# A change to a kernel

A Trainium2 kernel in raw Bass. Each change is traced through the code before it is run; then its result is given, and at the end why.

## The inputs

From the reference program:

~~~python
D_MODEL = 1024
BATCH = 1
SEQ = 256
DEPTH = 1
GRID_W = 64
CTX_LEN = 256
CONV_WIDTH = D_MODEL // 2
RET_HEADS = 4
RET_HEAD_DIM = (D_MODEL - CONV_WIDTH) // RET_HEADS
RET_WIDTH = RET_HEADS * RET_HEAD_DIM
MIX_WIDTH = CONV_WIDTH + RET_WIDTH
RET_CHUNK = 128
ROPE_BASE = 10000.0
N_EXPERTS = 16
EC_CAPACITY_FACTOR = 2
D_EXPERT = 2 * D_MODEL
RMS_EPS = 1e-6
GN_EPS = 1e-6
SPLITS = (CONV_WIDTH, CONV_WIDTH, CONV_WIDTH, RET_WIDTH, RET_WIDTH, RET_WIDTH, RET_WIDTH)
IN_COLS = sum(SPLITS)
SPLIT_IDX = tuple(int(s) for s in np.cumsum(SPLITS)[:-1])
CHUNK = 64
SSM_INNER = 1024
SSM_HEAD_DIM = 64
SSM_HEADS = SSM_INNER // SSM_HEAD_DIM
SSM_GROUPS = 2
SSM_STATE = 128
SSM_CONV = 4
SSM_CONV_DIM = SSM_INNER + 2 * SSM_GROUPS * SSM_STATE
LRU_WIDTH = 1024
LRU_BLOCKS = 16
LRU_BLOCK = LRU_WIDTH // LRU_BLOCKS
LRU_CONV = 4
LRU_C = 8.0
FFN_DIM = 3072
FFN_CONV = 3
N_BRANCHES = 2
N_IN = SSM_INNER + SSM_CONV_DIM + SSM_HEADS + 2 * LRU_WIDTH + N_BRANCHES * D_MODEL
def setup_inputs(seed=0):
    out = dict(first_inputs(seed))
    for name, value in second_inputs(seed + 1).items():
        if name != "x":
            out[name + "_2"] = value
    for name, value in third_inputs(seed + 2).items():
        if name != "x":
            out[name + "_3"] = value
    return out
def setup_inputs(seed=0):
    import zlib
    import numpy as np
    out = dict(_drawn_inputs(seed))
    spreads = {}
    factors = {'ssm_conv_b_2': 2.713,
     'lru_br_2': 8.0,
     'lru_bi_2': 8.0,
     'gate_b_2': 8.0,
     'ffn_conv_b_2': 3.191,
     'norm_gain_3': 5.452,
     'final_gain_3': 2.838,
     'rel_bias_3': 4.76,
     'gla_b_up_3': 5.438,
     'gla_norm_gain_3': 8.0,
     'swa_sinks_3': 8.0}
    for name, (base, spread) in spreads.items():
        noise = np.random.default_rng([zlib.crc32(name.encode()), seed]).standard_normal(out[name].shape)
        drawn = base * np.exp(spread * noise) if base else spread * noise
        out[name] = __import__('jax').numpy.asarray(drawn.astype(out[name].dtype))
    for name, factor in factors.items():
        out[name] = (out[name] * factor).astype(out[name].dtype)
    return out
~~~

## The kernel

This version passes the check below. Parts that the changes do not touch are left out, as marked.

~~~python
import math
from contextlib import ExitStack
from collections import namedtuple
import numpy as np
import concourse.bass as bass
from concourse import mybir
from concourse.alu_op_type import AluOpType as ALU
F32 = mybir.dt.float32
U32 = mybir.dt.uint32
ACT = mybir.ActivationFunctionType
AXX = mybir.AxisListType.X
P = 128
SEQ = 256
DM = 1024
KT = DM // P
TT = SEQ // P
EPS = 1e-6
# ... lines 18 to 30 left out
UNITS = 4
# ... lines 32 to 59 left out
    return out, at
P_AT, P_COLS = offsets(PARAMS)
# ... lines 62 to 82 stand in the diff
        last = nc.vector.scalar_tensor_tensor(out=out[:, s:SEQ], in0=src[:, 0:SEQ - s], scalar=w[:, taps - 1 - s:taps - s],
                                              in1=out[:, s:SEQ], op0=ALU.mult, op1=ALU.add)
# ... lines 85 to 87 left out
def spread(ap, axis, n):
    a = ap.unsqueeze(axis)
    shape = list(a.shape)
    shape[axis] = n
    return a.broadcast_to(shape)
def program(nc, d, out):
    ctx = ExitStack()
    with ctx:
        def sb(name, shape, dt=F32):
            return ctx.enter_context(nc.sbuf_tensor(name, shape, dt))
        s = namedtuple("Semaphores", SEMS)(*[ctx.enter_context(nc.semaphore(n)) for n in SEMS])
        ring_loaded = [ctx.enter_context(nc.semaphore(f"ring_loaded{i}")) for i in range(RING)]
        B = [ctx.enter_context(nc.psum_tensor(f"bank{i}", [P, 512], F32)) for i in range(8)]
# ... lines 101 to 104 left out
        X = sb("x_resid", [P, KT, SEQ])
        H = sb("h_normed", [P, KT, SEQ])
        SQ = sb("squares", [P, KT, SEQ])
        RS = sb("rstd", [P, 2, SEQ])
        U = sb("work", [P, 80 * SEQ])
        ones = sb("ones", [P, P])
        sm = sb("small", [P, 1024])
        idx_u = sb("topk_index", [EXPERTS, CAP], U32)
        def par(name, a=None, b=None):
            at, n = P_AT[name]
            return params[:, at + (0 if a is None else a):at + (n if b is None else b)]
# ... lines 116 to 118 left out
        def tiles(a, n):
            return U[:, a * SEQ:(a + n) * SEQ]
        def tiles3(a, n):
            return tiles(a, n).rearrange("p (n t) -> p n t", t=SEQ)
        def small(at, n):
            return sm[:, at:at + n]
        ident = con("ident")
        flat = lambda ap: ap[:, :, :].rearrange("p k t -> p (k t)")
# ... lines 127 to 132 left out
        MOD = small(256, 96).rearrange("p (n s) -> p n s", s=2)
        A1 = small(352, 16).rearrange("p (s k) -> p s k", s=2)
        A2 = small(368, 8)
        G1P = small(376, 8)
        G2P = small(384, 8)
# ... lines 138 to 144 left out
        SLOT_GATE = small(476, 16)
        VAL = small(492, 32)
# ... lines 147 to 152 stand in the diff
        LAMC = small(846, 8)
        LAMT = small(854, 8)
# ... lines 155 to 158 left out
        CTXR, HC = tiles3(0, 8), tiles3(8, 8)
        KQ = tiles3(16, 8)
        VX = tiles(24, 4).rearrange("p (t c) -> p t c", t=TT)
        KC = tiles(28, 4).rearrange("p (t h c) -> p t h c", t=TT, h=HEADS1)
        VC = tiles(32, 4).rearrange("p (t c) -> p t c", t=TT)
        G_, B_, C_, XI_ = tiles3(36, 4), tiles3(40, 4), tiles3(44, 4), tiles3(48, 4)
# ... lines 165 to 174 left out
        MIX, MO = tiles3(8, 8), tiles3(28, 8)
# ... lines 176 to 186 left out
        FO = tiles3(60, 8)
# ... lines 188 to 194 left out
        SEG = tiles(71, 3).rearrange("p (b l) -> p b l", b=2)
        LMASK = tiles3(74, 2)
# ... lines 197 to 200 left out
        PA, PB, MO2 = tiles3(29, 8), tiles3(21, 8), tiles3(13, 8)
        UP, FV = tiles3(0, 48), tiles3(48, FT)
        DO = tiles3(0, 8)
        PU2 = 44
        MID2 = 35
        L_LRU, L_SSM, L_OUT2, L_UP, L_DOWN, L_EVEN, L_OE, L_ODD, L_OO = (
            sum(D2_LAYERS[:n]) for n in range(1, len(D2_LAYERS)))
# ... lines 208 to 235 stand in the diff
            for k in range(KT):
# ... lines 237 to 294 left out
                unit2(L_SSM + n, YA)
# ... lines 296 to 305 stand in the diff
                for kg in range(3):
                    unit = L_DOWN + 3 * n + kg
# ... lines 308 to 312 left out
                    if block_ends(unit):
# ... lines 314 to 320 stand in the diff
                n = 0
                for j in range(ROUND):
                    unit = first + j
                    if block_ends(unit):
                        act.wait_ge(s.ring_used, r * RING + (d2_block(unit) + 1))
                    else:
                        n += 1
                        act.wait_ge(s.dense_mm, r * (ROUND - RING) + (mids + n))
# ... lines 329 to 345 stand in the diff
            fn(NEGA, par("a_log"), ACT.Exp).then_inc(s.a_exp, 1)
            soft(par("lru_lam"), LAMT).then_inc(s.lam_soft, 1)
            act.wait_ge(s.xbc_conv, 1)
# ... lines 349 to 351 left out
            for k in range(KT):
                act.wait_ge(s.ri_mm, k + 1)
                bank = B[4 + k % 4]
# ... lines 355 to 384 left out
            fn(flat(RS), flat(RS), ACT.Sqrt).then_inc(s.ya_rstd, 1)
            for n in range(4, 8):
                copy2(L_LRU + n, PB[:, n, :])
# ... lines 388 to 400 stand in the diff
                fn(tiles(48 + 8 * c, 8), tiles(48 + 8 * c, 8), ACT.Gelu_apprx_tanh).then_inc(s.ffn_gelu, 1)
            act.wait_ge(s.f_ready, 3)
# ... lines 403 to 415 stand in the diff
                return conv_taps(dve, nc, link, tiles(out_t, 1), tiles(src_t, 1), w, par(b, n, n + 1), 4)
            for n in range(12):
                last = conv(n, 53 + n, n, "ssm_conv_w", "ssm_conv_b")
            last.then_inc(s.xbc_conv, 1)
# ... lines 420 to 516 left out
            dve.wait_ge(s.g_sig, 1)
            dve.wait_ge(s.dense_sb, PU2 + L_SSM)
            link(v.tensor_tensor(PB, PB, GATE[:, 8:16, :], ALU.mult))
            dve.wait_ge(s.dense_sb, PU2 + L_OUT2)
# ... lines 521 to 530 stand in the diff
                    dve.wait_ge(s.dense_sb, r * ROUND + (PU2 + L_UP + 2 * j + 2))
# ... lines 532 to 534 left out
                    for n, (o, src) in enumerate(((conved, gate), (gate, value))):
# ... lines 536 to 542 left out
                        for shift in (1, 2):
                            dve.wait_ge(s.conv_step, r * 48 + (step + shift))
                            v.scalar_tensor_tensor(out=o[:, shift:SEQ], in0=src[:, 0:SEQ - shift], scalar=w(2 - shift),
                                                   in1=o[:, shift:SEQ], op0=ALU.mult, op1=ALU.add).then_inc(s.conv_step, 1)
            values = tiles(0, 48).rearrange("p (n a t) -> p n a t", a=2, t=SEQ)[:, :, 0, :]
            for c in range(3):
                dve.wait_ge(s.ffn_gelu, c + 1)
# ... lines 550 to 557 stand in the diff
        BV = tiles(22, 1).rearrange("p (t c) -> p t c", t=TT)
        LSG, SOFT, CUM = tiles3(23, 2), tiles3(25, 2), tiles3(27, 2)
# ... lines 560 to 565 left out
        GO, GR = tiles3(50, 4), tiles3(23, 4)
# ... lines 567 to 573 stand in the diff
        def bias_block(kind):
            toep = d["toep"]
            return [bass.AP(toep.tensor, kind * AH * P * TPITCH + first + P - 1,
                            [[TPITCH - 1, P], [P * TPITCH, AH], [1, n]]) for first, n in ((P, P), (0, 2 * P))]
        def side_block3(pool):
# ... lines 579 to 597 stand in the diff
                last = mm(B[4][:, n * SEQ:(n + 1) * SEQ], up[0:16, n * P:(n + 1) * P], DOWNR[0:16, :])
# ... lines 599 to 631 left out
            def attention(kind, q_of, k_of, v_of, heads_of_tile):
                base = AH * kind
                for h in range(AH):
                    if h >= 4:
                        pe.wait_ge(s.lg_sb, base + h - 3)
                    q, k, bank = q_of(h), k_of(h), B[4 + h % 4]
# ... lines 638 to 660 left out
                      lambda h, t: BV[:, t, 64 * (h // 4):64 * (h // 4) + 64], [(n, n + 4) for n in range(4)])
# ... lines 662 to 686 stand in the diff
                copy3(L_EVEN + n, AV[:, :, (n - 18) * P:(n - 17) * P], True)
            copy3(L_EVEN + 22, BV, True)
# ... lines 689 to 709 left out
            def attention(kind):
# ... lines 711 to 713 left out
                fn(tiles(56, 12), tiles(56, 12), ACT.Exp).then_inc(s.lg_exp, 1)
                for h in range(AH):
# ... lines 716 to 726 stand in the diff
                copy3(L_ODD + n, CV[:, :, (n - 18) * P:(n - 17) * P], True)
# ... lines 728 to 741 stand in the diff
            last.then_inc(s.gl_in, 1)
# ... lines 743 to 825 left out
            attention(0, float(64) ** -0.5)
# ... lines 827 to 845 stand in the diff
            def load(block_no, src, wait=True):
                if wait and block_no >= RING:
                    sp.wait_ge(s.ring_used, block_no - RING + 1)
# ... lines 849 to 860 left out
            with sp.Fori(0, EXPERTS) as e:
                for b in range(EXP_BLOCKS):
                    sp.wait_ge(s.ring_used, e * EXP_BLOCKS + (EXP_BLOCK0 + b - RING + 1))
                    if b < 4:
                        src = gate[:, bass.ds(e * KT + 2 * b, 2), :]
                    elif b < 8:
                        src = up[:, bass.ds(e * KT + 2 * (b - 4), 2), :]
                    else:
                        src = down[bass.ds(e, 1), b - 8].rearrange("e p j n -> p (e j) n")
                    slot = (EXP_BLOCK0 + b) % RING
                    sp.dma_start(ring[:, slot, :].rearrange("p (a n) -> p a n", a=src.shape[1]),
                                 src).then_inc(ring_loaded[slot], 16)
            with sp.Fori(0, D2_BLOCKS // RING) as r:
                for b in range(RING):
                    sp.wait_ge(s.ring_used, r * RING + (D2_BLOCK0 + b - RING + 1))
# ... lines 876 to 890 stand in the diff
            def mm(o, lhsT, rhs, start=True, stop=True):
# ... lines 892 to 915 stand in the diff
            for i in range(2 * AH):
                if i >= 2:
                    pe.wait_ge(s.toep_sb, i - 1)
# ... lines 919 to 924 left out
            for r in range(3):
# ... lines 926 to 938 left out
                    pe.wait_ge(s.mod_ready, r)
# ... lines 940 to 959 stand in the diff
            pe.wait_ge(s.qk_rot, 4)
            pe.wait_ge(s.dense_sb, 16)
# ... lines 962 to 975 left out
            for h in range(HEADS1):
                pe.wait_ge(s.sd_ready, h + 1)
                bank = B[SCORE_BANK[h]][:, 0:SEQ]
# ... lines 979 to 989 left out
            for i in range(8):
                pu, unit = 36 + i, 28 + i
                pe.wait_ge(s.dense_sb, pu - 3)
                blk, sub = D1_BLOCK0 + unit // UNITS, unit % UNITS
# ... lines 994 to 1005 stand in the diff
            for n in range(4):
# ... lines 1007 to 1030 left out
            with pe.Fori(0, EXPERTS) as e:
# ... lines 1032 to 1065 left out
                last.then_inc(s.acc_done, 1)
            for q in range(4):
# ... lines 1068 to 1075 stand in the diff
            def link(ins):
                steps[0] += 1
                ins.then_inc(s.act_step, 1)
                act.wait_ge(s.act_step, steps[0])
            units_done = [0]
            def unit_done(block_no, ends):
                if ends:
                    act.wait_ge(s.ring_used, block_no + 1)
                else:
                    units_done[0] += 1
# ... lines 1086 to 1096 stand in the diff
            act.dma_start(X[:, :, :], d["x"]).then_inc(s.x_in, 16)
            act.dma_start(lru_w[:, :, :, :], d["lru_w"]).then_inc(s.lru_in, 16)
            act.wait_ge(s.params_in, 16)
# ... lines 1100 to 1103 left out
            fn(LT, LT, ACT.Ln, bias=1.0).then_inc(s.decay_soft, 1)
            for i in range(2 * AH):
# ... lines 1106 to 1122 stand in the diff
            for h in range(HEADS1):
                fn(QFB[:, h, :], con("row1"), ACT.Exp, scale=LG[:, h:h + 1])
# ... lines 1125 to 1131 left out
            for pu, (unit, a, tokens_out) in enumerate(DENSE1):
                unit_done(D1_BLOCK0 + unit // UNITS, block_ends(unit, a))
                src, scale, i = B[pu % 4][:, 0:SEQ], 1.0, unit % 4
                if tokens_out:
                    src = src.rearrange("p (t c) -> p t c", t=TT)
                if unit < 4:
                    dst, scale = (KQ[:, i, :] if a == "x" else KC[:, :, i, :]), float(P) ** -0.5
                elif unit < 8:
                    dst = (VX if a == "x" else VC)[:, :, i * P:(i + 1) * P]
                else:
                    dst = (KQ[:, 4 + i, :], G_[:, i, :], B_[:, i, :], C_[:, i, :], XI_[:, i, :])[unit // 4 - 2]
# ... lines 1143 to 1151 left out
            act.wait_ge(s.yc_ready, 1)
            fn(tiles(16, 4), tiles(20, 4), ACT.Square).then_inc(s.ysq_ready, 1)
            act.wait_ge(s.yvar_ready, 1)
# ... lines 1155 to 1167 stand in the diff
                act.wait_ge(s.ht_tr, n + 1)
                fn(HT[:, n // 2, (n % 2) * 512:(n % 2 + 1) * 512], B[n][:], ACT.Copy).then_inc(s.ht_sb, 1)
# ... lines 1170 to 1172 left out
            with act.Fori(0, EXPERTS) as e:
                act.wait_ge(s.ring_used, e * EXP_BLOCKS + (EXP_BLOCK0 + 4))
                fn(SG, B[0][:], ACT.Silu).then_inc(s.silu_sb, 1)
                act.wait_ge(s.hid_tr, e + 1)
                fn(HIDT, B[0][:], ACT.Copy).then_inc(s.hidt_sb, 1)
                act.wait_ge(s.ring_used, e * EXP_BLOCKS + (EXP_BLOCK0 + 12))
# ... lines 1179 to 1215 stand in the diff
            v.tensor_copy(RELB[0:nb, :, :], spread(par("rel")[0:nb, :], 2, P)).then_inc(s.rel_ready, 1)
            dve.wait_ge(s.decay_soft, 1)
# ... lines 1218 to 1227 left out
            def modulation(r):
                dve.wait_ge(s.ada_tr, r + 1)
                bias = par("b_ada", 16 * r, 16 * r + 16).rearrange("p (j q) -> p j q", j=4)
# ... lines 1231 to 1234 left out
            def plus_one_times(o, scale, gain):
                link(v.scalar_tensor_tensor(out=o, in0=scale, scalar=1.0, in1=gain, op0=ALU.add, op1=ALU.mult))
            norm_invert(0)
# ... lines 1238 to 1253 stand in the diff
            cos = spread(con("cos_t").rearrange("p (t c) -> p t c", t=TT), 2, HEADS1)
# ... lines 1255 to 1307 left out
            dve.wait_ge(s.g_silu, 1)
            for h in range(HEADS1):
                last = v.scalar_tensor_tensor(out=MIX[:, 4 + h, :], in0=YC[:, h, :], scalar=par("ret_norm_g", h, h + 1),
# ... lines 1311 to 1320 stand in the diff
            link(v.tensor_tensor(LOGIT, B[4][:, 0:32].rearrange("p (t e) -> p t e", t=TT), spread(par("b_router"), 1, TT), ALU.add))
            link(v.tensor_reduce(RMAX, LOGIT, AXX, ALU.max))
            v.tensor_tensor(LOGIT, LOGIT, spread(RMAX, 2, EXPERTS), ALU.subtract).then_inc(s.logit_shift, 1)
# ... lines 1324 to 1349 left out
            with dve.Fori(0, EXPERTS) as e:
# ... lines 1351 to 1354 left out
                v.tensor_scalar(SELT, con("row"), SLOT_TOK[:, bass.ds(e, 1)], SLOT_GATE[:, bass.ds(e, 1)],
                                ALU.is_equal, ALU.mult).then_inc(s.selt_ready, 1)
# ... lines 1357 to 1367 stand in the diff
    ratio = np.log(np.maximum(n, 1).astype(np.float32) / np.float32(REL_EXACT)) / np.float32(math.log(REL_DIST / REL_EXACT))
# ... lines 1369 to 1500 left out
~~~

## The check

Each version is built for the chip and then run in the instruction-level simulator with its race detector on. The run must end, and the outputs must be finite and agree with the reference within bounds. A version can fail by a data race, a semaphore race, a deadlock, NaN or inf, wrong values, a read of memory that it has not written, or a refusal by the build. The simulator fills memory that was never written with NaN and refuses most reads of bytes that still belong to an earlier tile.

## Change 1, to the kernel above

~~~diff
--- before.py
+++ after.py
@@ -62,21 +62,21 @@
 C_AT, C_COLS = offsets(CONSTS)
 SEMS = """dense_sb ring_used dense_mm h_ready xc_ready lru_in ri_sig ri_mm cs_ready ssd_tr xbc_silu cb_mm ssd_sb cb_ready
 xs_tr lmask_ready seg_ready bc_mm xdt_ready m_ready ya_pair ssd_y yb_ready ya_sq ya_sum ya_ready mg_ready f_ready
-x2_ready dt_in dt_soft a_exp lam_soft xbc_conv lam_ready th_ready ly_gelu z_silu seg_exp lru_neg lru_root g_sig
+x_ready dt_in dt_soft a_exp lam_soft xbc_conv lam_ready th_ready ly_gelu z_silu seg_exp lru_neg lru_root g_sig
 ya_gated ya_inv ya_rstd conv_step ffn_gelu toep_stored lg_sb bias_in gl_mm kp_ready kp_tr att_mm kpt_ready kv_mm
 att_ready st_ready o_mm o_sq o_sb o_sum lg_mm lg_ready pt_sb pt_tr ao_ready ao_mm oa_var bqh_ready gl_in gl_soft
-gl_b gl_exp gl_left eg_silu o_rstd lg_shift lg_exp out_ready toep_sb out_stored norm_squared norm_inverted
+gl_b gl_exp gl_left eg_silu o_rstd lg_shift lg_exp out_ready out_stored toep_sb norm_squared norm_root
 norm_summed consts_in ones_ready rel_ready toep_mm c_ready ada_sb mod_ready ada_tr hc_ready hx_ready rot_mm
 kw_ready qk_rot state_mm state_sb score_mm qfb_ready sd_ready y_mm y_sb mean_mm ysq_ready var_mm mix_ready
 h2_ready router_mm ht_tr aff_ready aff_tr topk_ready slot_mm sel_ready ht_sb xs_sb xs_mm slots_ready xse_ready
-hid_ready hid_tr hidt_sb selt_ready y_low y_high acc_done act_step norm_scale params_in ctx_in x_in zeros_ready
-decay_soft ramp_ready dmat_ready xi_ready g_silu yc_ready yvar_ready yrstd_ready x1_ready logit_shift aff_exp
-silu_sb ffn_sb dve_step decay_ready""".split()
-DENSE1 = ([(u, a, a == "ctx" or u >= 4) for u in range(8) for a in ("x", "ctx")]
+hid_ready hid_tr hidt_sb selt_ready y_low y_high acc_done act_step params_in ctx_in x_in zeros_ready decay_soft
+ramp_ready dmat_ready xi_ready g_silu yc_ready yvar_ready yrstd_ready logit_shift aff_exp silu_sb ffn_sb dve_step
+norm_inverted decay_ready""".split()
+DENSE1 = ([(u, a, a == "ctx" or u >= 4) for u in range(8) for a in ("ctx", "x")]
           + [(u, "x", False) for u in range(8, 28)])
 SCORE_BANK = (6, 7, 4, 5)
-def block_ends(unit, act="ctx"):
-    return unit % UNITS == UNITS - 1 and (unit >= 8 or act == "ctx")
+def block_ends(unit, act="x"):
+    return unit % UNITS == UNITS - 1 and act == "x"
 def conv_taps(dve, nc, link, out, src, w, bias, taps):
     link(nc.vector.tensor_scalar(out, src, w[:, taps - 1:taps], bias, ALU.mult, ALU.add))
     for s in range(1, taps):
@@ -147,6 +147,7 @@
         IDXF = small(524, 32)
         IDX4 = small(556, 128)
         VAL4 = small(684, 128)
+        ROOT_WARM, EPS_COL = small(958, 12), small(957, 1)
         NEGA = small(812, 1)
         TOT = small(813, 1)
         LSH = small(814, 32).rearrange("p (t h) -> p t h", t=TT)
@@ -208,28 +209,29 @@
         PU3 = PU2 + L_DOWN + 8 - L_EVEN
         ROUND = RING * UNITS
         SSD_LEN = 3 * P
+        def units_through(unit):
+            return MID2 + sum(not block_ends(u) and not (L_DOWN <= u < L_EVEN and (u - L_DOWN) % 3 < 2) for u in range(unit + 1))
         def d2_block(unit):
             return D2_BLOCK0 + unit // UNITS
-        def tensor_dense2(pe, arrived, dense_unit, unit, act, pu, tokens_out=False):
+        def tensor_dense2(pe, arrived, dense_unit, unit, act, pu, tokens_out=False, ready=None):
             pe.wait_ge(s.dense_sb, pu - 3)
             arrived(d2_block(unit))
-            dense_unit(d2_block(unit), unit % UNITS, B[pu % 4], act, tokens_out).then_inc(
+            dense_unit(d2_block(unit), unit % UNITS, B[pu % 4], act, tokens_out, ready=ready).then_inc(
                 s.ring_used if block_ends(unit) else s.dense_mm, 1)
-        def tensor_loop2(pe, dense_unit, first, rounds, act):
+        def tensor_loop2(pe, dense_unit, first, rounds, act, ready):
             with pe.Fori(0, rounds) as r:
                 for j in range(ROUND):
                     unit = first + j
                     pe.wait_ge(s.dense_sb, r * ROUND + (PU2 + unit - 3))
                     blk = d2_block(unit)
                     pe.wait_ge(ring_loaded[blk % RING], r * 16 + uses(blk))
-                    dense_unit(blk, unit % UNITS, B[(PU2 + unit) % 4], act).then_inc(
+                    dense_unit(blk, unit % UNITS, B[(PU2 + unit) % 4], act, ready=None if j else ready).then_inc(
                         s.ring_used if block_ends(unit) else s.dense_mm, 1)
-        def tensor_block2(pe, mm, arrived, dense_unit, column_sums):
+        def tensor_block2(pe, mm, arrived, dense_unit, column_sum, column_sums):
             def unit2(unit, act):
                 tensor_dense2(pe, arrived, dense_unit, unit, act, PU2 + unit)
             column_sums(5)
-            pe.wait_ge(s.h_ready, 1)
-            tensor_loop2(pe, dense_unit, 0, 2, H)
+            tensor_loop2(pe, dense_unit, 0, 2, H, (s.h_ready, 0))
             unit2(32, H), unit2(33, H)
             pe.wait_ge(s.xc_ready, 1)
             pe.wait_ge(s.lru_in, 16)
@@ -296,10 +298,11 @@
             pe.wait_ge(s.mg_ready, 1)
             for n in range(8):
                 unit2(L_OUT2 + n, PA)
-            column_sums(6)
+                if n:
+                    column_sum(6, n - 1)
+            column_sum(6, KT - 1)
             column_sums(7)
-            pe.wait_ge(s.h_ready, 2)
-            tensor_loop2(pe, dense_unit, L_UP, 3, H)
+            tensor_loop2(pe, dense_unit, L_UP, 3, H, (s.h_ready, KT))
             for n in range(KT):
                 pu = PU2 + L_DOWN + n
                 pe.wait_ge(s.dense_sb, pu - 3)
@@ -314,7 +317,9 @@
                         last.then_inc(s.ring_used, 1)
                     elif kg == 2:
                         last.then_inc(s.dense_mm, 1)
-            column_sums(8)
+                if n:
+                    column_sum(8, n - 1)
+            column_sum(8, KT - 1)
         def scalar_loop2(act, fn, units_done, first, rounds):
             mids = units_done[0]
             with act.Fori(0, rounds) as r:
@@ -329,17 +334,18 @@
                     at = r * (ROUND * SEQ) + (unit - (0 if first == 0 else L_UP)) * SEQ
                     fn(U[:, bass.ds(at, SEQ)], B[(PU2 + unit) % 4][:, 0:SEQ], ACT.Copy).then_inc(s.dense_sb, 1)
             units_done[0] += rounds * (ROUND - RING)
-        def scalar_block2(act, fn, link, squares, norm_scale, unit_done, units_done):
-            def copy2(unit, dst):
+        def scalar_block2(act, fn, link, square, squares_of_x, root, unit_done, units_done):
+            def copy2(unit, dst, tile=None):
                 unit_done(d2_block(unit), block_ends(unit))
+                if tile is not None:
+                    square(tile, B[(PU2 + unit) % 4][:, 0:SEQ])
                 fn(dst, B[(PU2 + unit) % 4][:, 0:SEQ], ACT.Copy).then_inc(s.dense_sb, 1)
             def soft(x, t):
                 link(fn(t, x, ACT.Abs))
                 link(fn(t, t, ACT.Exp, scale=-1.0))
                 return fn(t, t, ACT.Ln, bias=1.0)
-            act.wait_ge(s.x2_ready, 1)
-            squares(flat(X))
-            norm_scale(5)
+            squares_of_x(s.x_ready, KT)
+            root(5)
             scalar_loop2(act, fn, units_done, 0, 2)
             act.wait_ge(s.dt_in, 1)
             soft(DT, ADT).then_inc(s.dt_soft, 1)
@@ -388,13 +394,10 @@
             for n in range(8):
                 copy2(L_SSM + n, PA[:, n, :])
             for n in range(8):
-                copy2(L_OUT2 + n, MO2[:, n, :])
-            act.wait_ge(s.dense_sb, PU2 + L_UP)
-            squares(tiles(13, 8))
-            norm_scale(6)
-            act.wait_ge(s.x2_ready, 2)
-            squares(flat(X))
-            norm_scale(7)
+                copy2(L_OUT2 + n, MO2[:, n, :], tile=n)
+            root(6)
+            squares_of_x(s.x_ready, 2 * KT)
+            root(7)
             scalar_loop2(act, fn, units_done, L_UP, 3)
             for c in range(3):
                 act.wait_ge(s.conv_step, 48 * (c + 1))
@@ -403,13 +406,12 @@
             for n in range(KT):
                 unit = L_DOWN + 3 * n + 2
                 unit_done(d2_block(unit), block_ends(unit))
+                square(n, B[(PU2 + L_DOWN + n) % 4][:, 0:SEQ])
                 fn(DO[:, n, :], B[(PU2 + L_DOWN + n) % 4][:, 0:SEQ], ACT.Copy).then_inc(s.dense_sb, 1)
-            act.wait_ge(s.dense_sb, PU2 + L_DOWN + 8)
-            squares(tiles(0, 8))
-            norm_scale(8)
-        def vector_block2(dve, v, link, norm_invert, norm_apply):
+            root(8)
+        def vector_block2(dve, v, link, norm_invert, norm_to, add_normed):
             norm_invert(5)
-            norm_apply(H, X, par("mix_pre")).then_inc(s.h_ready, 1)
+            norm_to(H, X, par("mix_pre"), s.h_ready)
             def conv(n, out_t, src_t, w, b):
                 w = par(w, 4 * n, 4 * n + 4)
                 dve.wait_ge(s.dense_sb, PU2 + src_t + 1)
@@ -521,10 +523,10 @@
             link(v.tensor_tensor(PA, PA, GATE[:, 0:8, :], ALU.mult))
             v.tensor_tensor(PA, PA, PB, ALU.add).then_inc(s.mg_ready, 1)
             norm_invert(6)
-            link(norm_apply(MO2, MO2, par("mix_post")))
-            v.tensor_tensor(X[:, :, :], X[:, :, :], MO2, ALU.add).then_inc(s.x2_ready, 1)
+            dve.wait_ge(s.dense_sb, PU2 + L_UP)
+            add_normed(MO2, par("mix_post"))
             norm_invert(7)
-            norm_apply(H, X, par("ffn_pre")).then_inc(s.h_ready, 1)
+            norm_to(H, X, par("ffn_pre"), s.h_ready)
             w_at, b_at = P_AT["ffn_conv_w"][0], P_AT["ffn_conv_b"][0]
             with dve.Fori(0, 3) as r:
                 for j in range(8):
@@ -550,8 +552,8 @@
                 v.tensor_tensor(FV[:, 8 * c:8 * c + 8, :], FV[:, 8 * c:8 * c + 8, :], values[:, 8 * c:8 * c + 8, :],
                                 ALU.mult).then_inc(s.f_ready, 1)
             norm_invert(8)
-            link(norm_apply(DO, DO, par("ffn_post")))
-            v.tensor_tensor(X[:, :, :], X[:, :, :], DO, ALU.add).then_inc(s.x2_ready, 1)
+            dve.wait_ge(s.dense_sb, PU2 + L_DOWN + KT)
+            add_normed(DO, par("ffn_post"))
         AQ, AK, DOWNR, AG = tiles3(0, 2), tiles3(2, 2), tiles(4, 1), tiles3(5, 4)
         BQ, BK, BG = tiles3(9, 4), tiles(13, 1), tiles3(14, 4)
         AV = tiles(18, 4).rearrange("p (t c) -> p t c", t=TT)
@@ -567,7 +569,6 @@
         LOG = tiles(56, 12).rearrange("p (h j) -> p h j", j=TPITCH)
         BIAS = tiles(68, 12).rearrange("p (h j) -> p h j", j=TPITCH)
         BQH = SQ
-        EO, OO = tiles3(0, 8), tiles3(20, 8)
         CQ, CK, CG = tiles3(0, 8), tiles3(8, 2), tiles3(10, 8)
         CV = tiles(18, 2).rearrange("p (t c) -> p t c", t=TT)
         NCH = SEQ // CHUNK
@@ -579,19 +580,18 @@
             pool.wait_ge(s.toep_stored, 16)
             for kind in range(2):
                 if kind == 0:
-                    pool.wait_ge(s.x2_ready, 3)
+                    pool.wait_ge(s.x_ready, 4 * KT)
                 else:
                     pool.wait_ge(s.lg_sb, AH)
                 first, second = bias_block(kind)
                 pool.dma_start(BIAS[:, :, 0:P], first).then_inc(s.bias_in, 16)
                 pool.dma_start(BIAS[:, :, P:3 * P], second).then_inc(s.bias_in, 16)
-        def tensor_block3(pe, mm, arrived, dense_unit, column_sums):
-            def unit3(unit, act, tokens_out=False):
-                tensor_dense2(pe, arrived, dense_unit, unit, act, PU3 + unit, tokens_out)
+        def tensor_block3(pe, mm, arrived, dense_unit, column_sum, column_sums):
+            def unit3(unit, act, tokens_out=False, ready=None):
+                tensor_dense2(pe, arrived, dense_unit, unit, act, PU3 + unit, tokens_out, ready)
             column_sums(9)
-            pe.wait_ge(s.h_ready, 3)
             for n in range(EVEN3):
-                unit3(L_EVEN + n, H, n >= 18)
+                unit3(L_EVEN + n, H, n >= 18, None if n else (s.h_ready, 2 * KT))
             pe.wait_ge(s.dense_sb, PU3 + L_EVEN + 5)
             up = par("gla_w_up")
             for n in range(2):
@@ -662,25 +662,29 @@
             pe.wait_ge(s.ao_ready, 4)
             for n in range(8):
                 unit3(L_OE + n, H)
-            column_sums(10)
-            pe.wait_ge(s.h_ready, 4)
+                if n > 1:
+                    column_sum(10, n - 2)
+            column_sum(10, KT - 2)
+            column_sum(10, KT - 1)
             for n in range(ODD3):
-                unit3(L_ODD + n, H, n >= 18)
+                unit3(L_ODD + n, H, n >= 18, None if n else (s.h_ready, 3 * KT))
             pe.wait_ge(s.dense_sb, PU3 + L_OO)
             attention(1, lambda h: CQ[:, h, :], lambda h: CK[:, h // 4, :],
                       lambda h, t: CV[:, t, P * (h // 4):P * (h // 4) + P], [(n,) for n in range(AH)])
             pe.wait_ge(s.ao_ready, 12)
             for n in range(8):
                 unit3(L_OO + n, H)
-            column_sums(11)
-        def scalar_block3(act, fn, link, squares, norm_scale, unit_done, units_done):
+                if n > 1:
+                    column_sum(11, n - 2)
+            column_sum(11, KT - 2)
+            column_sum(11, KT - 1)
+        def scalar_block3(act, fn, link, squares_of_x, root, unit_done, units_done):
             def copy3(unit, dst, tokens_out=False):
                 unit_done(d2_block(unit), block_ends(unit))
                 src = B[(PU3 + unit) % 4][:, 0:SEQ]
                 fn(dst, src.rearrange("p (t c) -> p t c", t=TT) if tokens_out else src, ACT.Copy).then_inc(s.dense_sb, 1)
-            act.wait_ge(s.x2_ready, 3)
-            squares(flat(X))
-            norm_scale(9)
+            squares_of_x(s.x_ready, 3 * KT)
+            root(9)
             for n in range(18):
                 copy3(L_EVEN + n, tiles(n, 1))
             for n in range(18, 22):
@@ -716,11 +720,9 @@
                     act.wait_ge(s.pt_tr, AH * kind + h + 1)
                     fn(LOG[:, h, :], B[4 + h % 4][:, 0:3 * P], ACT.Copy).then_inc(s.pt_sb, 1)
             attention(0)
-            for n in range(8):
-                copy3(L_OE + n, EO[:, n, :])
-            act.wait_ge(s.x2_ready, 4)
-            squares(flat(X))
-            norm_scale(10)
+            units_done[0] = units_through(L_ODD - 1)
+            squares_of_x(s.dense_sb, PU3 + L_OE)
+            root(10)
             for n in range(18):
                 copy3(L_ODD + n, tiles(n, 1))
             for n in range(18, ODD3):
@@ -728,14 +730,17 @@
             act.wait_ge(s.dense_sb, PU3 + L_OO)
             fn(tiles(10, 8), tiles(10, 8), ACT.Silu).then_inc(s.eg_silu, 1)
             attention(1)
-            for n in range(8):
-                copy3(L_OO + n, OO[:, n, :])
-            act.wait_ge(s.x2_ready, 5)
-            squares(flat(X))
-            norm_scale(11)
-        def vector_block3(dve, v, link, norm_invert, norm_apply):
+            squares_of_x(s.dense_sb, PU3 + L_OO)
+            root(11)
+        def vector_block3(dve, v, link, norm_invert, norm_to):
+            def add_unit(unit, n):
+                if block_ends(unit):
+                    dve.wait_ge(s.ring_used, d2_block(unit) + 1)
+                else:
+                    dve.wait_ge(s.dense_mm, units_through(unit))
+                v.tensor_tensor(X[:, n, :], X[:, n, :], B[(PU3 + unit) % 4][:, 0:SEQ], ALU.add).then_inc(s.dense_sb, 1)
             norm_invert(9)
-            norm_apply(H, X, par("norm_gain", 0, 8)).then_inc(s.h_ready, 1)
+            norm_to(H, X, par("norm_gain", 0, 8), s.h_ready)
             dve.wait_ge(s.gl_mm, 1)
             for n in range(2):
                 last = v.tensor_scalar(LSG[:, n, :], B[4][:, n * SEQ:(n + 1) * SEQ], par("gla_b_up", n, n + 1), None, ALU.add)
@@ -827,19 +832,19 @@
             for n in range(4):
                 dve.wait_ge(s.ao_mm, n + 1)
                 v.tensor_tensor(H[:, 4 + n, :], B[4 + n][:, 0:SEQ], BG[:, n, :], ALU.mult).then_inc(s.ao_ready, 1)
-            dve.wait_ge(s.dense_sb, PU3 + L_ODD)
-            v.tensor_tensor(X[:, :, :], X[:, :, :], EO, ALU.add).then_inc(s.x2_ready, 1)
+            for n in range(8):
+                add_unit(L_OE + n, n)
             norm_invert(10)
-            norm_apply(H, X, par("norm_gain", 8, 16)).then_inc(s.h_ready, 1)
+            norm_to(H, X, par("norm_gain", 8, 16), s.h_ready)
             attention(1, float(P) ** -0.5)
             dve.wait_ge(s.eg_silu, 2)
             for n in range(AH):
                 dve.wait_ge(s.ao_mm, 4 + n + 1)
                 v.tensor_tensor(H[:, n, :], B[4 + n % 4][:, 0:SEQ], CG[:, n, :], ALU.mult).then_inc(s.ao_ready, 1)
-            dve.wait_ge(s.dense_sb, PU3 + L_OO + 8)
-            v.tensor_tensor(X[:, :, :], X[:, :, :], OO, ALU.add).then_inc(s.x2_ready, 1)
+            for n in range(8):
+                add_unit(L_OO + n, n)
             norm_invert(11)
-            norm_apply(X, X, par("final_gain")).then_inc(s.out_ready, 1)
+            norm_to(X, X, par("final_gain"), s.out_ready)
         block = ctx.enter_context(nc.Block())
         @block.sync
         def _(sp):
@@ -876,15 +881,16 @@
                     slot = (D2_BLOCK0 + b) % RING
                     sp.dma_start(ring[:, slot, :], d["dense2"][bass.ds(r * RING + b, 1)]
                                  .rearrange("b p n -> p (b n)")).then_inc(ring_loaded[slot], 16)
+            for q in range(4):
+                sp.wait_ge(s.out_ready, 2 * q + 2)
+                sp.dma_start(out[:, 2 * q:2 * q + 2, :], X[:, 2 * q:2 * q + 2, :]).then_inc(s.out_stored, 16)
+            sp.wait_ge(s.out_stored, 64)
         @block.gpsimd
         def _(pool):
             pool.wait_ge(s.toep_sb, 16)
             pool.dma_start(d["toep"].rearrange("h p j -> p h j")[:, :, 0:TOEP], TW[:, :, 0:TOEP]).then_inc(s.toep_stored, 16)
             side_block3(pool)
-            pool.wait_ge(s.out_ready, 1)
-            pool.dma_start(out, X[:, :, :]).then_inc(s.out_stored, 16)
             pool.wait_ge(s.lru_in, 16)
-            pool.wait_ge(s.out_stored, 16)
             pool.wait_ge(s.toep_stored, 16)
         @block.tensor
         def _(pe):
@@ -892,24 +898,31 @@
                 return nc.tensor.matmul(o, lhsT, rhs, start=start, stop=stop)
             def arrived(block_no):
                 pe.wait_ge(ring_loaded[block_no % RING], uses(block_no))
-            def dense_unit(block_no, sub, bank, act, tokens_out=False, start=True, stop=True):
+            def dense_unit(block_no, sub, bank, act, tokens_out=False, start=True, stop=True, ready=None):
                 if not tokens_out:
                     for k in range(KT):
+                        if ready:
+                            pe.wait_ge(ready[0], ready[1] + k + 1)
                         last = mm(bank[:, 0:SEQ], weights(block_no, sub, k), act[:, k, :],
                                   start and k == 0, stop and k == KT - 1)
                 else:
                     for t in range(TT):
                         for k in range(KT):
+                            if ready and t == 0:
+                                pe.wait_ge(ready[0], ready[1] + k + 1)
                             last = mm(bank[:, t * P:(t + 1) * P], act[:, k, t * P:(t + 1) * P],
                                       weights(block_no, sub, k), k == 0, k == KT - 1)
                 return last
+            def column_sum(i, k, bank=7):
+                pe.wait_ge(s.norm_squared, KT * i + k + 1)
+                if i and k == 0:
+                    pe.wait_ge(s.norm_root, i)
+                last = mm(B[bank][:, 0:SEQ], ones[:], SQ[:, k, :], k == 0, k == KT - 1)
+                if k == KT - 1:
+                    last.then_inc(s.norm_summed, 1)
             def column_sums(i, bank=7):
-                pe.wait_ge(s.norm_squared, i + 1)
-                if i:
-                    pe.wait_ge(s.norm_inverted, i)
                 for k in range(KT):
-                    last = mm(B[bank][:, 0:SEQ], ones[:], SQ[:, k, :], k == 0, k == KT - 1)
-                last.then_inc(s.norm_summed, 1)
+                    column_sum(i, k, bank)
             pe.wait_ge(s.consts_in, 16)
             pe.wait_ge(s.ones_ready, 1)
             pe.wait_ge(s.rel_ready, 1)
@@ -940,20 +953,19 @@
                 for q in range(4):
                     last = nc.tensor.transpose(B[1][:, q * P:(q + 1) * P], ADA[:, q * P:(q + 1) * P], ident)
                 last.then_inc(s.ada_tr, 1)
-            pe.wait_ge(s.hc_ready, 1)
-            pe.wait_ge(s.hx_ready, 1)
             pe.wait_ge(s.mod_ready, 3)
             for pu, (unit, act, tokens_out) in enumerate(DENSE1):
                 if pu >= 4:
                     pe.wait_ge(s.dense_sb, pu - 3)
                 blk, sub = D1_BLOCK0 + unit // UNITS, unit % UNITS
                 arrived(blk)
-                last = dense_unit(blk, sub, B[pu % 4], H if act == "x" else HC, tokens_out)
+                last = dense_unit(blk, sub, B[pu % 4], H if act == "x" else HC, tokens_out,
+                                  ready=(s.hc_ready, 0) if pu == 0 else (s.hx_ready, 0) if pu == 1 else None)
                 last.then_inc(s.ring_used if block_ends(unit, act) else s.dense_mm, 1)
                 if pu == 24:
                     pe.wait_ge(s.dense_sb, 20)
                     pe.wait_ge(s.toep_sb, 2 * AH)
-                    pe.wait_ge(s.norm_inverted, 2)
+                    pe.wait_ge(s.norm_root, 2)
                     for i in range(4):
                         mm(B[4 + i][:], con("swap"), tiles(16 + 2 * i, 2)).then_inc(s.rot_mm, 1)
             pe.wait_ge(s.kw_ready, 2)
@@ -994,12 +1006,15 @@
                 arrived(blk)
                 last = dense_unit(blk, sub, B[pu % 4], MIX)
                 last.then_inc(s.ring_used if block_ends(unit) else s.dense_mm, 1)
-            column_sums(2)
+                if i:
+                    column_sum(2, i - 1)
+            column_sum(2, KT - 1)
             column_sums(3)
-            pe.wait_ge(s.h2_ready, 1)
             wr = par("w_router").rearrange("p (k e) -> p k e", k=KT)
             for t in range(TT):
                 for k in range(KT):
+                    if t == 0:
+                        pe.wait_ge(s.h2_ready, k + 1)
                     last = mm(B[4][:, t * EXPERTS:(t + 1) * EXPERTS], H[:, k, t * P:(t + 1) * P], wr[:, k, :], k == 0, k == KT - 1)
             last.then_inc(s.router_mm, 1)
             pe.wait_ge(s.dense_sb, 44)
@@ -1068,8 +1083,8 @@
                 last = mm(B[4 + q][:], ZERO[0:1, 0:P], ZERO[0:1, :], False, True)
             last.then_inc(s.acc_done, 1)
             column_sums(4, bank=3)
-            tensor_block2(pe, mm, arrived, dense_unit, column_sums)
-            tensor_block3(pe, mm, arrived, dense_unit, column_sums)
+            tensor_block2(pe, mm, arrived, dense_unit, column_sum, column_sums)
+            tensor_block3(pe, mm, arrived, dense_unit, column_sum, column_sums)
         @block.scalar
         def _(act):
             steps = [0]
@@ -1086,11 +1101,16 @@
                     act.wait_ge(s.dense_mm, units_done[0])
             def fn(o, i, f, **kw):
                 return nc.scalar.activation(o, i, f, **kw)
-            def squares(src):
-                return fn(flat(SQ), src, ACT.Square).then_inc(s.norm_squared, 1)
-            def norm_scale(i):
-                act.wait_ge(s.norm_inverted, i + 1)
-                fn(RS[:, 0, :], RS[:, 0, :], ACT.Sqrt).then_inc(s.norm_scale, 1)
+            def square(k, src):
+                fn(SQ[:, k, :], src, ACT.Square).then_inc(s.norm_squared, 1)
+            def squares_of_x(ready, count):
+                for k in range(KT):
+                    act.wait_ge(ready, count + k + 1)
+                    square(k, X[:, k, :])
+            def root(i, bank=7):
+                fn(ROOT_WARM[:, i:i + 1], ones[:, 0:1], ACT.Sqrt)
+                act.wait_ge(s.norm_summed, i + 1)
+                fn(RS[:, i % 2, :], B[bank][:, 0:SEQ], ACT.Sqrt, scale=1.0 / DM, bias=EPS_COL).then_inc(s.norm_root, 1)
             act.dma_start(params[:], d["params"]).then_inc(s.params_in, 16)
             act.dma_start(consts[:], d["consts"]).then_inc(s.consts_in, 16)
             act.dma_start(CTXR, d["ctx"]).then_inc(s.ctx_in, 16)
@@ -1106,17 +1126,20 @@
                 act.wait_ge(s.toep_mm, i + 1)
                 fn(TW[:, i, 0:TOEP], B[4 + i % 2][:, 0:TOEP], ACT.Copy).then_inc(s.toep_sb, 1)
             act.wait_ge(s.ctx_in, 16)
-            squares(tiles(0, 8))
-            norm_scale(0)
+            for k in range(KT):
+                square(k, CTXR[:, k, :])
+            act.wait_ge(s.ones_ready, 2)
+            root(0)
             act.wait_ge(s.x_in, 16)
-            squares(flat(X))
+            for k in range(KT):
+                square(k, X[:, k, :])
+            root(1)
             def ada_copy(r):
                 act.wait_ge(s.ring_used, 4 * (r + 1))
                 if r:
                     act.wait_ge(s.ada_tr, r)
                 fn(ADA, B[0][:], ACT.Copy).then_inc(s.ada_sb, 1)
             ada_copy(0)
-            norm_scale(1)
             act.wait_ge(s.consts_in, 16)
             act.wait_ge(s.ramp_ready, 1)
             fn(tiles(60, 8), tiles(60, 8), ACT.Exp).then_inc(s.dmat_ready, 1)
@@ -1155,13 +1178,11 @@
             fn(tiles(52, 4), tiles(52, 4), ACT.Sqrt).then_inc(s.yrstd_ready, 1)
             for i in range(8):
                 unit_done(D1_BLOCK0 + (28 + i) // UNITS, block_ends(28 + i))
+                square(i, B[(36 + i) % 4][:, 0:SEQ])
                 fn(MO[:, i, :], B[(36 + i) % 4][:, 0:SEQ], ACT.Copy).then_inc(s.dense_sb, 1)
-            act.wait_ge(s.dense_sb, 44)
-            squares(tiles(28, 8))
-            norm_scale(2)
-            act.wait_ge(s.x1_ready, 1)
-            squares(flat(X))
-            norm_scale(3)
+            root(2)
+            squares_of_x(s.x_ready, 0)
+            root(3)
             act.wait_ge(s.logit_shift, 1)
             fn(LOGIT, LOGIT, ACT.Exp).then_inc(s.aff_exp, 1)
             for n in range(4):
@@ -1179,37 +1200,54 @@
                 fn(YE[:, 0:512], B[2][:], ACT.Copy).then_inc(s.y_low, 1)
             act.wait_ge(s.acc_done, EXPERTS + 1)
             for q in range(4):
+                fn(SQ[:, 2 * q:2 * q + 2, :].rearrange("p k t -> p (k t)"), B[4 + q][:], ACT.Square).then_inc(s.norm_squared, 2)
+            for q in range(4):
                 last = fn(FO[:, 2 * q:2 * q + 2, :].rearrange("p k t -> p (k t)"), B[4 + q][:], ACT.Copy)
             last.then_inc(s.ffn_sb, 1)
-            act.wait_ge(s.ffn_sb, 1)
-            squares(tiles(60, 8))
-            norm_scale(4)
-            scalar_block2(act, fn, link, squares, norm_scale, unit_done, units_done)
-            scalar_block3(act, fn, link, squares, norm_scale, unit_done, units_done)
+            root(4, bank=3)
+            scalar_block2(act, fn, link, square, squares_of_x, root, unit_done, units_done)
+            scalar_block3(act, fn, link, squares_of_x, root, unit_done, units_done)
         @block.vector
         def _(dve):
-            steps = [0]
+            steps, rstd = [0], [None]
             v = nc.vector
             def link(ins):
                 steps[0] += 1
                 ins.then_inc(s.dve_step, 1)
                 dve.wait_ge(s.dve_step, steps[0])
-            def norm_invert(i, bank=7):
-                dve.wait_ge(s.norm_summed, i + 1)
-                link(v.tensor_scalar(RS[:, 0, :], B[bank][:, 0:SEQ], 1.0 / DM, EPS, ALU.mult, ALU.add))
-                v.reciprocal(RS[:, 0, :], RS[:, 0, :]).then_inc(s.norm_inverted, 1)
-                dve.wait_ge(s.norm_scale, i + 1)
-            def norm_apply(dst, src, gain, shift=None):
-                if shift is None:
-                    for k in range(KT):
-                        last = v.scalar_tensor_tensor(out=dst[:, k, :], in0=src[:, k, :], scalar=gain[:, k:k + 1],
-                                                      in1=RS[:, 0, :], op0=ALU.mult, op1=ALU.mult)
-                    return last
-                link(v.tensor_tensor(dst, src, spread(RS[:, 0, :], 1, KT), ALU.mult))
+            def mark(ins):
+                steps[0] += 1
+                ins.then_inc(s.dve_step, 1)
+                return steps[0]
+            def norm_invert(i):
+                rstd[0] = RS[:, i % 2, :]
+                dve.wait_ge(s.norm_root, i + 1)
+                v.reciprocal(rstd[0], rstd[0]).then_inc(s.norm_inverted, 1)
+                dve.wait_ge(s.norm_inverted, i + 1)
+            def times_rstd(dst, src, gain, k):
+                return v.scalar_tensor_tensor(out=dst[:, k, :], in0=src[:, k, :], scalar=gain[:, k:k + 1],
+                                              in1=rstd[0], op0=ALU.mult, op1=ALU.mult)
+            def norm_to(dst, src, gain, ready):
                 for k in range(KT):
-                    last = v.tensor_scalar(dst[:, k, :], dst[:, k, :], gain[:, k:k + 1], shift[:, k:k + 1], ALU.mult, ALU.add)
-                return last
+                    times_rstd(dst, src, gain, k).then_inc(ready, 1)
+            def norm_shift(dst, src, gain, shift, ready):
+                scaled = mark(times_rstd(dst, src, gain, 0))
+                for k in range(KT):
+                    done = scaled
+                    if k + 1 < KT:
+                        scaled = mark(times_rstd(dst, src, gain, k + 1))
+                    dve.wait_ge(s.dve_step, done)
+                    v.tensor_scalar(dst[:, k, :], dst[:, k, :], shift[:, k:k + 1], None, ALU.add).then_inc(ready, 1)
+            def add_normed(src, gain):
+                scaled = mark(times_rstd(src, src, gain, 0))
+                for k in range(KT):
+                    done = scaled
+                    if k + 1 < KT:
+                        scaled = mark(times_rstd(src, src, gain, k + 1))
+                    dve.wait_ge(s.dve_step, done)
+                    v.tensor_tensor(X[:, k, :], X[:, k, :], src[:, k, :], ALU.add).then_inc(s.x_ready, 1)
             v.memset(ones[:], 1.0).then_inc(s.ones_ready, 1)
+            v.memset(EPS_COL, EPS).then_inc(s.ones_ready, 1)
             v.memset(small(0, KT * 32), 0.0).then_inc(s.zeros_ready, 1)
             dve.wait_ge(s.params_in, 16)
             nb = REL_BUCKETS + 1
@@ -1238,16 +1276,15 @@
             modulation(0)
             for a in range(2):
                 plus_one_times(A1[:, a, :], MOD[:, 8:16, a], par("pre_mix_g"))
-            norm_apply(HC, CTXR, A1[:, 1, :], MOD[:, 0:8, 1]).then_inc(s.hc_ready, 1)
+            norm_shift(HC, CTXR, A1[:, 1, :], MOD[:, 0:8, 1], s.hc_ready)
             norm_invert(1)
-            norm_apply(H[:, :, :], X[:, :, :], A1[:, 0, :], MOD[:, 0:8, 0]).then_inc(s.hx_ready, 1)
+            norm_shift(H, X, A1[:, 0, :], MOD[:, 0:8, 0], s.hx_ready)
             modulation(1)
             modulation(2)
             plus_one_times(A2, MOD[:, 32:40, 0], par("pre_ffn_g"))
             link(v.tensor_tensor(G1P, MOD[:, 16:24, 0], par("post_mix_g"), ALU.mult))
             link(v.tensor_tensor(G2P, MOD[:, 40:48, 0], par("post_ffn_g"), ALU.mult))
             dve.wait_ge(s.toep_mm, 2 * AH)
-            dve.wait_ge(s.hc_ready, 1)
             dve.wait_ge(s.dense_sb, 8)
             rot = ROT.rearrange("p (t h c) -> p t h c", t=TT, h=HEADS1)
             half = P // 2
@@ -1311,10 +1348,10 @@
                                               in1=G_[:, h, :], op0=ALU.mult, op1=ALU.mult)
             last.then_inc(s.mix_ready, 1)
             norm_invert(2)
-            link(norm_apply(MO, MO, G1P))
-            v.tensor_tensor(X[:, :, :], X[:, :, :], MO, ALU.add).then_inc(s.x1_ready, 1)
+            dve.wait_ge(s.dense_sb, 44)
+            add_normed(MO, G1P)
             norm_invert(3)
-            norm_apply(H[:, :, :], X[:, :, :], A2, MOD[:, 24:32, 0]).then_inc(s.h2_ready, 1)
+            norm_shift(H, X, A2, MOD[:, 24:32, 0], s.h2_ready)
             v.memset(ZERO[0:1, :], 0.0)
             v.memset(XS[:, :, EXPERTS * CAP:], 0.0)
             dve.wait_ge(s.router_mm, 1)
@@ -1357,11 +1394,10 @@
                 dve.wait_ge(s.ring_used, e * EXP_BLOCKS + (EXP_BLOCK0 + 12))
                 v.tensor_copy(YE[:, 512:1024], B[3][:]).then_inc(s.y_high, 1)
             dve.wait_ge(s.ffn_sb, 1)
-            norm_invert(4, bank=3)
-            link(norm_apply(FO, FO, G2P))
-            v.tensor_tensor(X[:, :, :], X[:, :, :], FO, ALU.add).then_inc(s.x2_ready, 1)
-            vector_block2(dve, v, link, norm_invert, norm_apply)
-            vector_block3(dve, v, link, norm_invert, norm_apply)
+            norm_invert(4)
+            add_normed(FO, G2P)
+            vector_block2(dve, v, link, norm_invert, norm_to, add_normed)
+            vector_block3(dve, v, link, norm_invert, norm_to)
 def bucket_table():
     dist = 2 * P - 1 - np.arange(TOEP)
     n = np.maximum(dist, 0)
~~~

### Trace

1. Hunks in order.
 - SEMS drops `x1_ready x2_ready norm_scale` and adds `x_ready norm_root`. DENSE1 puts ctx before x, and `block_ends` follows.
 - `ROOT_WARM` (small 958..969) and `EPS_COL` (957) are new.
 - `units_through` and a `ready` pair in the dense helpers are new. Blocks 1 to 3 interleave `column_sum` in bank 7 with dense units.
 - ACT squares PSUM banks straight into SQ, and `root(i)` writes `RS[:, i % 2, :]`.
 - EO and OO vanish. DVE `add_unit` adds banks 0..3 to X and increments `dense_sb`.
 - The store moves from the pool queue to sync, in four parts.
 - `norm_apply` splits into `norm_to`, `norm_shift` and `add_normed`.

2. DENSE1 and block ends. pu 0 is (0, ctx, True), pu 1 is (0, x, False), pu 6 is (3, ctx), pu 7 is (3, x).
 - `unit % UNITS == UNITS - 1 and act == "x"` releases the block at pu 7, the later of its users. ACT calls the same predicate per entry.
 - pu 0 waits `hc_ready` 1..8 in its t == 0 pass, and pu 1 waits `hx_ready` 1..8. Later units follow on the same queue.
 - Does the removed DVE wait on `hc_ready` matter? It was followed by `dve.wait_ge(s.dense_sb, 8)`, and a first copy already needs all eight HC tiles. The first eight entries are the same set as before, so KQ and KC are whole.

3. Count for `units_through`. DENSE1 has 36 entries, 7 of them ending blocks, giving 29 on `dense_mm`. The eight MIX units 28..35 end at 31 and 35, giving 6. The sum is 35, which is MID2.
 - In the down layer PE increments `dense_mm` only for kg == 2 without a block end. The exclusion `(u - L_DOWN) % 3 < 2` says the same.
 - ACT skips the OE units, and `units_done[0] = units_through(L_ODD - 1)` restores its count.

4. `dense_sb` now has two incrementing engines. Can an increment from one stand in for the other's?
 - DVE's first is for L_OE, whose matmul waits `ao_ready` 4, and that depends on V, the last EVEN copies. So ACT's EVEN increments are past.
 - ACT's next is for L_ODD, whose matmul waits `h_ready` 3*KT+1..32. Those come from `norm_to` after all eight `add_unit` calls.
 - The phases are disjoint. PE's `pu - 3` still names the right reader: L_ODD+3 waits for all of OE.

5. `x_ready`: MO gives 8, FO 16, MO2 24, DO 32. The waits are 1..8, 9..16, 17..24, 25..32, and pool waits `4 * KT` = 32. `h_ready`: norm 5 gives 8, norm 7 16, norm 9 24, norm 10 32. The ready bases 0, KT, 2*KT and 3*KT match. Inside `Fori` the repeated wait stays true.

6. Startup order: `root(1)` now precedes `ada_copy(0)` on ACT. Is there a cycle?
 - `root(1)` needs `norm_summed` 2, thus PE's `column_sums(1)`, which needs `norm_root` 1 and `norm_squared` 9..16. Both come from earlier ACT instructions.
 - If `column_sums(1)` stood after the wait for `ada_sb` inside PE's r loop, the two would block each other. The PE lines that call it are left out.
 - The printed transposes and the dense part do not hold the call. Nothing printed shows it behind `ada_sb`, so no cycle is shown.

7. RS slots. Can `root(i)` overwrite slot i % 2 while norm i-2 is read?
 - `root(2)` needs MIX matmuls, far behind norm 0. `root(4)` follows `x_ready` squares issued after `add_normed(MO)`. `root(8)` follows norm 6 through X and norm 7. `root(11)` follows norm 9 through H.
 - The YA section uses all of RS, between norms 5 and 6. `root(6)` needs OUT2 matmuls that wait on `mg_ready`, which DVE raises after its YA work. The slots are safe.

8. SQ reuse. Norm 1 squares come after `root(0)`, which waits for column sum 0, and every later norm repeats that order. BQH = SQ: DVE writes it after `norm_invert(9)`. Norm 10 squares wait `dense_sb` PU3+L_OE+1, which lies behind attention's PE reads. For norm 4, four squares increment by 2 each, 32 to 40, and `column_sum(4, k)` waits 33..40.

9. Bank 7 and the interleaved sums. `column_sum(i, 0)` waits `norm_root` i, so `root(i-1)` has read the bank.
 - Before norm 10, `ao_ready` 4 says DVE has read banks 4..7. Before norm 11, `ao_ready` 12 says so. For norm 6, `mg_ready` does.
 - The dense units use banks 0..3, so the PSUM page's rule about a `first_mm` clearing another open group in the same bank does not bite.
 - Norm 4 sums into bank 3, read by `root(4, bank=3)`. Unit 3 of block 2 next writes bank 3, behind `h_ready`, so after `root(5)`.

10. Interleave liveness. PE finishes OE unit 2, then needs SQ tile 0. That needs DVE's add of unit 0 and ACT past `attention(0)`, both earlier than any later PE work. For MIX, OUT2 and down, the sum of n-1 follows unit n, and ACT squares n-1 before copying it. The bank is not overwritten early, since `dense_sb` rises only on the copy, after the square on a FIFO engine.

11. DVE ordering. The Trainium skill's VectorE page warns that a same-engine read after write needs a semaphore.
 - `norm_invert` waits `norm_inverted` before using the reciprocal. `norm_shift` and `add_normed` wait `done` before reading tile k. With one tile in flight, `steps[0]` runs one ahead, and later `link` counts include it.
 - X added and then read by `norm_shift` or `norm_to`: all eight squares lie before `norm_root`, so the adds are complete.

12. New operands. The ScalarE page gives func(scale * in + bias) with a [P, 1] pointer bias, so sqrt(sum/1024 + eps) then reciprocal is the same rstd. EPS_COL and `ones` are written first: `act.wait_ge(s.ones_ready, 2)` precedes `root(0)`. ROOT_WARM reaches 969 of 1024. Its neighbours in the left-out small declarations cannot be seen; the printed ones end at 861. `add_unit` has one PSUM input.

13. In-place scratch. MO2, MO, DO and FO are scaled after `dense_sb` PU2+L_UP, 44, PU2+L_DOWN+KT and `ffn_sb` 1. UP copies over MO2 and EVEN copies over DO need `h_ready`, raised after `add_normed`. Removing EO and OO frees tiles and moves no reader.

14. Store. Waits of 2, 4, 6, 8 on `out_ready` match two tiles each, and 4 × 16 = 64 closes the run. Pool dropped both its out waits together.

15. Weighing. No printed line breaks. The riskiest new access is DVE's read of banks 0..3 in `add_unit`, closed by `dve.wait_ge(s.dense_mm, units_through(unit))` with its `ring_used` branch, and by PE's `pu - 3` wait. The remaining doubt is the unseen place of `column_sums(1)` and the unseen small columns. The forecast is a pass.

Verdict before the run: it passes the check (chance of passing: 82 in 100).

### Result

The version passed the check.

## Why change 1 passed

A near version failed with a data race:

~~~text
RaceCondition: Single-core race (core 0)
WRITE(rstd) without proper synchronization with prior op WRITE(rstd) which is DVE instruction #14, but this WRITE is only synchronized with DVE instructions through #4.
Prior Instruction I-4781 : DVE Reciprocal wait:S[norm_root]>=1 out=[dt.float32@rstd_set:[[512, 128], [1, 256]]] in=[dt.float32@rstd_set:[[512, 128], [1, 256]]]  update:S[norm_inverted]++1
Current Instruction I-3689 : ACT Activation wait:S[norm_summed]>=2 out=[dt.float32@rstd_set:[[512, 128], [1, 256]]] in=[dt.float32@bank7_set:[[512, 128], [1, 256]], dt.float32@small_set+957:[[1024, 128], [1, 1]], 0.0009765625, 0] func=ActivationFunctionType.Sqrt  update:S[norm_root]++1
~~~

From that version to this one:

~~~diff
--- before.py
+++ after.py
@@ -1111,5 +1111,5 @@
                 fn(ROOT_WARM[:, i:i + 1], ones[:, 0:1], ACT.Sqrt)
                 act.wait_ge(s.norm_summed, i + 1)
-                fn(RS[:, 0, :], B[bank][:, 0:SEQ], ACT.Sqrt, scale=1.0 / DM, bias=EPS_COL).then_inc(s.norm_root, 1)
+                fn(RS[:, i % 2, :], B[bank][:, 0:SEQ], ACT.Sqrt, scale=1.0 / DM, bias=EPS_COL).then_inc(s.norm_root, 1)
             act.dma_start(params[:], d["params"]).then_inc(s.params_in, 16)
             act.dma_start(consts[:], d["consts"]).then_inc(s.consts_in, 16)
@@ -1210,5 +1210,5 @@
         @block.vector
         def _(dve):
-            steps = [0]
+            steps, rstd = [0], [None]
             v = nc.vector
             def link(ins):
@@ -1221,10 +1221,11 @@
                 return steps[0]
             def norm_invert(i):
+                rstd[0] = RS[:, i % 2, :]
                 dve.wait_ge(s.norm_root, i + 1)
-                v.reciprocal(RS[:, 0, :], RS[:, 0, :]).then_inc(s.norm_inverted, 1)
+                v.reciprocal(rstd[0], rstd[0]).then_inc(s.norm_inverted, 1)
                 dve.wait_ge(s.norm_inverted, i + 1)
             def times_rstd(dst, src, gain, k):
                 return v.scalar_tensor_tensor(out=dst[:, k, :], in0=src[:, k, :], scalar=gain[:, k:k + 1],
-                                              in1=RS[:, 0, :], op0=ALU.mult, op1=ALU.mult)
+                                              in1=rstd[0], op0=ALU.mult, op1=ALU.mult)
             def norm_to(dst, src, gain, ready):
                 for k in range(KT):
~~~

The place most easily broken is the start, where ACT issues `root(0)` and `root(1)` with only the squares of X between them.

`root(1)` waits `norm_summed` 2. PE gives that after `column_sum(1, 0)` has waited `norm_root` 1, and that semaphore says only that ACT has written the first root. It says nothing of DVE's reciprocal, nor of the DVE instructions that read it to make the HC tiles.

In the near version both roots write `RS[:, 0, :]`. The message names exactly that pair: the DVE Reciprocal that waits `norm_root` 1 and the ACT Activation that waits `norm_summed` 2, both on the first 256 columns of rstd. In this version `RS[:, i % 2, :]` sends the second root to slot 1, and `rstd[0]` makes the reciprocal and `times_rstd` follow.

Slot 0 is next written by `root(2)`. It needs the MIX matmuls, which lie behind `hc_ready` and so behind norm 0's last read.

The kernel before change 1 used one slot safely: DVE itself wrote it after its earlier `norm_apply`, whose reads of it a `link` or a later DVE wait had covered, and ACT's in-place root waited `s.norm_inverted, i + 1`.

The deciding rule comes from the message and the code: one engine's write needs a semaphore path from the other engine's earlier accesses to those bytes. The skill's overview agrees that engines synchronize only through semaphores.

On a chip. No chip run of this version is shown, and a pass in the simulator leaves that open.

The trace in hindsight. Step 7 decided it, by asking whether `root(i)` can overwrite slot i % 2 while norm i-2 is in use. It left unsaid that root i and norm i-1 fall in different slots, the very pair the near version broke, and the last step named `add_unit` as riskiest instead. Recounted: 29 + 6 = 35, the `x_ready` and `h_ready` targets, and 4 × 16 = 64 all hold. Step 2 says that KQ is whole after the first eight entries, which is false: they write only `KQ[:, 0:4, :]`, and units 8 to 11 write the rest later; the outcome does not turn on it. Steps 6 and 12 left open the unseen place of `column_sums(1)` and the unseen small columns; the pass settles both for the simulator. Step 8 leaned on left-out lines for BQH.

To carry over. When a change lets one engine start the next round on a semaphore raised before the other engine has finished the last round, check each shared scratch buffer for a wait covering that engine's final access, or for a second slot whose reuse is ordered.
